# A change to a kernel

A Trainium2 kernel in raw Bass. Each change is traced through the code before it is run; then its result is given, and at the end why.

## The inputs

From the reference program:

~~~python
D_MODEL = 2048
BATCH = 1
SEQ = 256
DEPTH = 1
D_MIX = D_MODEL
D_POOL = D_MIX // 4
D_HYENA = 3 * D_MIX // 8
D_GMLP = D_MIX - D_POOL - D_HYENA
POOL_WINDOWS = (2, 4, 8, 16)
N_POOL_GROUPS = len(POOL_WINDOWS)
POOL_GROUP_DIM = D_POOL // N_POOL_GROUPS
HYENA_GROUP_DIM = 128
N_HYENA_GROUPS = D_HYENA // HYENA_GROUP_DIM
FILTER_BANDS = 16
FILTER_EMB = 1 + 2 * FILTER_BANDS
FILTER_HIDDEN = 64
DECAY_TARGET = 1e-2
FAST_DECAY_PCT = 0.3
SLOW_DECAY_PCT = 1.5
CHUNK = 128
GMLP_HEAD_DIM = 128
N_GMLP_HEADS = D_GMLP // GMLP_HEAD_DIM
D_IN_PROJ = D_POOL + 3 * D_HYENA + 2 * D_GMLP
D_FF = 5632
CONV_WIDTH = 3
RMS_EPS = 1e-6
LN_EPS = 1e-5
CHUNK_2 = 64
N_MEM = 256
NORM_EPS = 1e-6
NEG_INF = -1e30
A_HEADS = 8
A_HEAD_DIM = 128
A_WIDTH = A_HEADS * A_HEAD_DIM
A_LEFT_CHUNKS = 8
A_BAND = (A_LEFT_CHUNKS + 1) * CHUNK_2
REL_CLIP = 128
B_HEADS = 16
B_HEAD_DIM = 64
B_WIDTH = B_HEADS * B_HEAD_DIM
DECAY_LORA = 64
ICLR_LORA = 64
GN_EPS = 64e-5
C_HEADS = 4
C_HEAD_DIM = 256
def setup_inputs(seed=0):
    out = dict(first_inputs(seed))
    for name, value in second_inputs(seed + 1).items():
        if name != "x":
            out[name + "_2"] = value
    return out
def setup_inputs(seed=0):
    import zlib
    import numpy as np
    out = dict(_drawn_inputs(seed))
    spreads = {}
    factors = {'pool_b': 5.084,
     'hy_short_b': 6.621,
     'hy_filt_freq1': 8.0,
     'hy_filt_freq2': 8.0,
     'gm_ln_g': 2.891,
     'gm_ln_b': 7.042,
     'ffn_conv_b': 4.235,
     'a_q_g_2': 8.0,
     'a_k_g_2': 8.0,
     'b_mu_w_2': 64.0,
     'b_k_k_2': 64.0,
     'b_k_a_2': 12.271,
     'b_ln_b_2': 22.113,
     'mem_norm_g_2': 8.0,
     'c_q_g_2': 8.0,
     'c_k_g_2': 8.0,
     'a_rel_bias_2': 8.0,
     'b_w2_2': 5.691,
     'b_ln_w_2': 4.678}
    for name, (base, spread) in spreads.items():
        noise = np.random.default_rng([zlib.crc32(name.encode()), seed]).standard_normal(out[name].shape)
        drawn = base * np.exp(spread * noise) if base else spread * noise
        out[name] = jnp.asarray(drawn.astype(out[name].dtype))
    for name, factor in factors.items():
        out[name] = (out[name] * factor).astype(out[name].dtype)
    return out
~~~

## The kernel

This version passes the check below. Parts that the changes do not touch are left out, as marked.

~~~python
from contextlib import ExitStack, contextmanager
from itertools import count
import numpy as np
import concourse.bass as bass
from concourse import mybir
ALU = mybir.AluOpType
ACT = mybir.ActivationFunctionType
F32 = mybir.dt.float32
F32R = mybir.dt.float32r
AX_X = mybir.AxisListType.X
P = 128
T = 256
# ... lines 13 to 15 left out
D_HY = HY * P
FF_TILES = 5632 // P
FF_HALF = FF_TILES // 2
CHUNK = 64
NCH = T // CHUNK
# ... lines 21 to 29 left out
RING = 4
# ... lines 31 to 51 left out
NPAR = _at
# ... lines 53 to 62 left out
def const_tables():
# ... lines 64 to 66 left out
    eye = (r == c)
# ... lines 68 to 76 left out
def hyena_tables():
# ... lines 78 to 87 left out
    tt = np.linspace(0.0, 1.0, T, dtype=f32)[:, None]
# ... lines 89 to 94 left out
    decay = np.exp(-(tt * np.abs(deltas)[None, :]).astype(np.float64)).astype(f32)
    decay = decay.reshape(P, 2, D_HY)
# ... lines 97 to 122 left out
        before = {k: base.get(k, 0) + extra.get(k, 0) for k in keys}
# ... lines 124 to 132 left out
def build(nc, a):
    out_ap = a["out"]
    with ExitStack() as ctx:
# ... lines 136 to 139 left out
        banks = [ctx.enter_context(nc.psum_tensor(f"bank{i}", [P, 512], F32)) for i in range(8)]
# ... lines 141 to 144 left out
        par = sb("par", [P, NPAR])
# ... lines 146 to 154 left out
        def place(name, shape, at, dt=F32):
# ... lines 156 to 175 left out
        decay = place("decay", [P, 2, D_HY], 70 * K)
# ... lines 177 to 224 left out
        bd = {}
        at = 40 * K
# ... lines 227 to 233 left out
        decay_c = [place(f"m_decay{j}", [P, NCH, 1], 71 * K + 32 * j) for j in range(2)]
# ... lines 235 to 237 left out
        at = 80 * K
# ... lines 239 to 256 left out
        S = place("S", [P, 2, CHUNK], at)
        SA = place("SA", [P, 2, CHUNK], 19 * K)
        S_dec = place("S_dec", [P, CHUNK], at + 1024)
# ... lines 260 to 290 left out
        psum_for_dve = sem("psum_for_dve")
        psum_for_act = sem("psum_for_act")
# ... lines 293 to 296 left out
        dve_step = sem("dve_step")
# ... lines 298 to 338 left out
        def con_(name):
            s, n = CC[name]
            return con[:, s:s + n]
# ... lines 342 to 345 left out
        HALVES = (slice(0, 64), slice(64, P))
        STATE = (2, 6)
        OUT = (6, 2)
        def b64(bank):
            return banks[bank][:, 0:NCH * CHUNK].rearrange("p (c t) -> p c t", c=NCH)
        def upper64(bank):
            return banks[bank][:, T:T + NCH * CHUNK].rearrange("p (c t) -> p c t", c=NCH)
        def out_of(h):
            return banks[OUT[h]][HALVES[h], T:2 * T]
        def bcast(ap2d, n):
            return ap2d.unsqueeze(1).broadcast_to([P, n, ap2d.shape[1]])
# ... lines 357 to 359 left out
        def _(pool):
# ... lines 361 to 374 left out
            for c in range(4):
                cs = slice(4 * c, 4 * c + 4)
                pool.dma_start(memx[:, cs, :], a["memT"][:, cs, :]).then_inc(mem_in[c], 16)
# ... lines 378 to 383 left out
        def _(pe):
            n = Counts(pe)
            slots = count()
            def mm(out, lhsT, rhs, start=True, stop=True):
                return pe.matmul(out, lhsT, rhs, start=start, stop=stop, skip_group_check=True)
# ... lines 389 to 415 left out
            def from_dve(k=1):
                pe.wait_ge(dve_for_pe, n.next("dve", k))
            def from_act(k=1):
                pe.wait_ge(act_for_pe, n.next("act", k))
            def norm_sums(*accs, k=2):
# ... lines 421 to 424 left out
                m.then_inc(psum_for_act, 1)
# ... lines 426 to 430 left out
            mm(banks[3][0:64, 0:T], fw1[:, :], feat[:, :]).then_inc(psum_for_dve, 1)
# ... lines 432 to 434 left out
            mm(banks[3][0:64, 0:T], fw2[:, :], fh[3][:, :]).then_inc(psum_for_dve, 1)
# ... lines 436 to 438 left out
            def filter_products(c, *qs):
                for q in qs:
                    mm(banks[LAST_FILTER[c][q]][:, 0:384], by_parity(fh[3][:, :])[:, c, :],
                       fw3[:, q * 384:(q + 1) * 384]).then_inc(psum_for_dve, 1)
# ... lines 443 to 450 left out
            for tab, src in ((0, f_sum), (1, f_bwd)):
                for odd in range(2):
                    for c in range(2):
                        if tab and odd:
                            pe.wait_ge(even_kept, c + 1)
                        mm(banks[FILTER_BANKS[tab][odd][c]][:, 0:384], dft[:, tab, odd, 0:P],
                           src[:, odd, c * 384:(c + 1) * 384]).then_inc(psum_for_dve if odd else psum_for_act, 1)
# ... lines 458 to 461 left out
            for c in range(2):
                for half in range(2):
# ... lines 464 to 467 left out
                    m.then_inc(psum_for_act, 1)
# ... lines 469 to 471 left out
            for i, (f, c) in enumerate(((0, 0), (0, 1), (1, 0), (1, 1))):
# ... lines 473 to 479 left out
                m.then_inc(psum_for_dve, 1)
            group(0, h_hi, h_lo)
            from_dve(3)
            for j in range(HY):
# ... lines 484 to 487 left out
                if j % 2:
                    m.then_inc(psum_for_dve, 1)
            from_act()
            for j in range(HY):
                m = mm(banks[6][:, 0:T], con_("ones"), gv[:, j, :], j == 0, j == HY - 1)
            m.then_inc(psum_for_dve, 1)
            group(1, h_hi, h_lo)
            from_act()
            for j in range(HY):
                m = mm(banks[7][:, 0:T], con_("ones"), gsq[:, j, :], j == 0, j == HY - 1)
            m.then_inc(psum_for_act, 1)
            group(0, h_hi, h_lo)
            from_dve()
            for e in range(HY):
                for c in range(2):
                    i = 2 * c + e % 2
                    m = pe.transpose(banks[3 + e // 2][:, i * P:(i + 1) * P], gv[:, e, c * P:(c + 1) * P],
                                     con_("ident"))
                if e % 2:
                    m.then_inc(psum_for_act, 1)
# ... lines 508 to 510 left out
            for e in range(HY):
# ... lines 512 to 514 left out
                if e % 2:
                    m.then_inc(psum_for_dve, 1)
# ... lines 517 to 519 left out
            m.then_inc(psum_for_dve, 1)
# ... lines 521 to 525 left out
            tiles_in = [n.next("dve") for _ in range(8)]
            in_order = (dve_for_pe, tiles_in[1::2])
            def mean_square():
                pe.wait_ge(dve_for_pe, tiles_in[7])
                for t in range(2):
                    m = mm(banks[2][:, 0:T], con_("ones"), acc_x[:, t, :], t == 0, t == 1)
                m.then_inc(psum_for_act, 1)
            for half in range(2):
# ... lines 534 to 538 left out
                for q in range(4):
# ... lines 540 to 544 left out
                    for u in range(11):
# ... lines 546 to 551 left out
                        for kk in range(2):
                            for t in range(4):
                                o = p2(pair[t // 2])[:, t % 2, :]
                                wh, wl = wh4[:, kk, t * P:(t + 1) * P], wl4[:, kk, t * P:(t + 1) * P]
                                rh, rl = m_hi[:, 2 * u + kk, :], m_lo[:, 2 * u + kk, :]
                                mm(o, wh, rh, u == 0 and kk == 0 and t % 2 == 0, False)
                                mm(o, wh, rl, False, False)
                                m = mm(o, wl, rh, False, u == 10 and kk == 1 and t % 2 == 1)
# ... lines 560 to 562 left out
            ident = con_("ident")
            def channel_sums(src, bank=7):
                for s in range(2):
                    m = mm(banks[bank][:, 0:T], con_("ones"), src[:, s, :], s == 0, s == 1)
                m.then_inc(psum_for_act, 1)
# ... lines 568 to 570 left out
            def lora_products(*heads_):
                for j in heads_:
# ... lines 573 to 575 left out
                    mm(banks[5 + j % 2][:, 0:T], lora[64:128, j * P:(j + 1) * P], lt[64:128, :])\
                        .then_inc(psum_for_act, 1)
# ... lines 578 to 582 left out
            def values_turned(g):
# ... lines 584 to 590 left out
                m.then_inc(psum_for_act, 1)
# ... lines 592 to 596 left out
            group(MEM_BANKS[3], mh_hi, mh_lo, after={1: key_sums})
            group(MEM_BANKS[4], mh_hi, mh_lo, after={0: lora_and_keys, 1: lambda: lora_products(0, 1),
                                                     2: lambda: lora_products(2, 3), 3: lambda: lora_products(4, 5)})
            group(MEM_BANKS[5], mh_hi, mh_lo, after={0: lambda: lora_products(6, 7), 1: lambda: values_turned(0)})
# ... lines 601 to 621 stand in the diff
                if half != 1:
                    if k % 4 == 0:
                        pe.wait_ge(bank_read[bank], n.now(("fill", bank)))
                        n.next(("fill", bank))
# ... lines 626 to 629 left out
                for kk in {None: range(4), 0: range(2), 1: range(2, 4)}[half]:
                    for t in range(2):
                        wh = w_hi[slot][:, kk, t * P:(t + 1) * P]
                        wl = w_lo[slot][:, kk, t * P:(t + 1) * P]
                        rh, rl = hi[:, (k % 4) * UK + kk, :], lo[:, (k % 4) * UK + kk, :]
                        mm(o[:, t, :], wh, rh, k % 4 == 0 and kk == 0 and t == 0, False)
                        mm(o[:, t, :], wh, rl, False, False)
                        m = mm(o[:, t, :], wl, rh, False, k % 4 == 3 and kk == 3 and t == 1)
# ... lines 638 to 650 left out
                    two_halves(ones_r).then_inc(qk_sums, 1)
            def chain_of(w):
                def sa_of(c):
                    return SA[:, c % 2, :] if c else w["SA0"][:, 0, :]
# ... lines 655 to 677 stand in the diff
                        hs = HALVES[h]
# ... lines 679 to 684 stand in the diff
                state, output, solve = chain_of(chains[1 - g % 2])
                m = {name: of(t) for name, t in bd.items()}
                a_ = lambda hs, c: small["a"][hs, c * CHUNK:(c + 1) * CHUNK]
                v_ = lambda hs, c: small["v"][hs, c * CHUNK:(c + 1) * CHUNK]
                units(0)
                from_dve()
# ... lines 691 to 701 stand in the diff
                t.then_inc(psum_for_act, 1)
                units(1)
                if chain:
# ... lines 705 to 722 stand in the diff
                    from_dve()
# ... lines 724 to 732 stand in the diff
                units(3)
                if chain:
                    from_dve()
# ... lines 736 to 746 stand in the diff
                if chain:
                    from_dve()
# ... lines 749 to 767 stand in the diff
                from_dve()
                for i, o in enumerate((0, P, 2 * P)):
                    t = pe.transpose(banks[7][:, i * P:(i + 1) * P], prb[:, o:o + P], ident)
                t.then_inc(psum_for_act, 1)
                units(6)
                if chain:
                    from_dve()
# ... lines 775 to 781 stand in the diff
                mm(banks[5][:, 0:P], av_t[:, 0, :], prt[:, 0:P])
                mm(banks[5][:, P:T], av_t[:, 0, :], prt[:, P:T], True, False)
                mm(banks[5][:, P:T], av_t[:, 1, :], prt[:, T:T + P], False, True).then_inc(psum_for_dve, 1)
# ... lines 785 to 791 stand in the diff
                    units(8)
                    if chain:
                        squares_sum()
                    from_act(2)
# ... lines 796 to 800 left out
            def squares_sum():
                from_dve()
                mm(banks[5][:, 0:T], head_r[:, :], g_hi[:, :], True, False)
                mm(banks[5][:, 0:T], head_r[:, :], g_lo[:, :], False, True).then_inc(psum_for_act, 1)
            def last_chain(units):
# ... lines 806 to 829 left out
                output(3).then_inc(psum_for_act, 1)
# ... lines 831 to 848 left out
            def scores(h):
# ... lines 850 to 854 left out
                m.then_inc(psum_for_dve, 1)
            def weights_turned(h):
# ... lines 857 to 863 left out
                m.then_inc(psum_for_act, 1)
            def attended(h):
# ... lines 866 to 870 left out
                m.then_inc(psum_for_dve, 1)
# ... lines 872 to 911 left out
        def _(sp):
            sp.dma_start(par[:, 0:KT], a["par"][:, 0:KT]).then_inc(gain_in, 16)
            for s in range(RING):
# ... lines 915 to 918 left out
                cs = slice(4 * s + 2 * (s == 0), 4 * s + 4)
                sp.dma_start(x[:, cs, :], a["xT"][:, cs, :]).then_inc(x_in[s], 16)
            sp.dma_start(con[:, :], a["con"]).then_inc(tab_in, 16)
            sp.dma_start(par[:, KT:NPAR], a["par"][:, KT:NPAR]).then_inc(tab_in, 16)
            at = RING
            for first, units in ((RING, FIRST_BLOCK - RING), (MEM_AT, 12), (FIRST_BLOCK, U_LORA), (MEM_AT + 12, 20),
                                 (FIRST_BLOCK + U_LORA, U_RA + U_C), (MEM_AT + U_MEM, U_MERGE + U_OUT)):
                with sp.Fori(0, units // RING) as i:
                    for s in range(RING):
                        sp.wait_ge(split_done, i * RING + (at + s - RING + 1))
# ... lines 929 to 937 left out
        def _(act):
# ... lines 939 to 942 left out
            def copy(out, in_, scale=1.0):
                return act.activation(out, in_, ACT.Copy, scale=scale)
            def split():
# ... lines 946 to 950 left out
                copy(w_hi[slot][:, :, :], raw[slot][:, :, :]).then_inc(hi_done, 1)
# ... lines 952 to 956 left out
            def psum(k=1):
                act.wait_ge(psum_for_act, n.next("psum", k))
            def from_dve(k=1):
                act.wait_ge(dve_for_act, n.next("dve", k))
            def to_pe(ins):
                ins.then_inc(act_for_pe, 1)
            def to_dve(ins):
                ins.then_inc(act_for_dve, 1)
            def squares(src, sq, arrived):
                for c in range(4):
                    act.wait_ge(arrived[c], 16)
                    cs = slice(4 * c, 4 * c + 4)
# ... lines 969 to 972 left out
            def high_halves(f, hi, with_units=False, quarters=range(4)):
                for c in quarters:
                    if with_units:
                        split()
                    cs = slice(4 * c, 4 * c + 4)
# ... lines 978 to 989 left out
            for quarters in ((0,), (1, 2), (3,), ()):
                split()
                for c in quarters:
                    cs = slice(4 * c, 4 * c + 4)
# ... lines 994 to 999 left out
            copy(head_r[:, :], con_("head_ones")).then_inc(ones_rounded, 1)
# ... lines 1001 to 1113 left out
            def memory_high(q, u):
                if q == 1 and u < 4:
                    cs = slice(4 * u, 4 * u + 4)
# ... lines 1117 to 1145 left out
            def keys_kept(g):
                b = mem_bank(g)
                to_pe(act.activation(msq[:, :, :], b, ACT.Square))
                copy(mk[:, 2 * g:2 * g + 2, :], b).then_inc(bank_read[MEM_BANKS[g]], 1)
# ... lines 1150 to 1153 left out
            def values_kept(g):
                copy(cpair[:, :, :], mem_bank(4 + g)).then_inc(bank_read[MEM_BANKS[4 + g]], 1)
            def values_turned(g):
                psum()
                to_pe(copy(mvt[:, :, g * 2 * P:(g + 1) * 2 * P], banks[2][:, :].rearrange("p (c t) -> p c t", c=2)))
# ... lines 1159 to 1166 left out
            to_dve(act.activation(root3[:, :], root3[:, :], ACT.Sqrt, bias=con_("eps12"), scale=1.0 / D))
# ... lines 1168 to 1186 left out
            copy(lx[:, 1:257], p2(1)[:, 0, :]).then_inc(bank_read[1], 1)
# ... lines 1188 to 1195 left out
            act.activation(spare[:, 0:1], con_("eps6"), ACT.Sigmoid)
# ... lines 1197 to 1209 left out
            to_dve(copy(spare[:, 1:2], yall[:, 0, 0:1]))
# ... lines 1211 to 1222 left out
            def flat(t):
                return t[:, :, :].rearrange("p c t -> p (c t)")
            def keep(dst, src):
                psum()
                to_pe(copy(flat(dst), src[:, 0:NCH * CHUNK]))
            ep4 = small["ep"][:, :].rearrange("p (c t) -> p c t", c=NCH)
            def heads(k, g, par):
# ... lines 1230 to 1233 left out
                if k == 3:
                    copy(small["pr"][:, 1:257], p2(0)[:, 0, :])
                    copy(small["pk"][:, 1:257], p2(0)[:, 1, :]).then_inc(bank_read[0], 1)
                if k == 7:
                    act.wait_ge(keys_ready, n.next("keys"))
                    to_dve(copy(s_hi[:, :, :], sqrk[:, :, :]))
                    copy(small["pv"][:, 1:257], p2(1)[:, 0, :])
# ... lines 1241 to 1244 left out
                if k == 11:
# ... lines 1246 to 1248 left out
                    copy(qk[:, :, :], p2(0)).then_inc(bank_read[0], 1)
                if k == 13:
                    act.wait_ge(qk_sums, n.now("qk"))
                    to_dve(act.activation(flat(qr), banks[7][:, :], ACT.Sqrt, bias=con_("eps6"), scale=1.0 / P))
                    cg_ = yall[:, 8 + g, :]
                    cg4 = cg_.rearrange("p (c t) -> p c t", c=NCH)
                    rate = float(np.exp(-0.5))
                    act.activation(decay_c[par][:, :, :], cg4[:, :, CHUNK - 1:CHUNK], ACT.Exp, scale=-rate)
                    act.activation(ep4[:, :, 1:65], cg4, ACT.Exp, scale=-rate)
                    to_dve(act.activation(small["en"][:, :], cg_, ACT.Exp, scale=rate))
                if k == 15:
                    to_pe(copy(avf[:, :], p2(1)[:, 0, :]))
                    to_dve(act.activation(az[:, :], p2(1)[:, 1, :], ACT.Tanh, scale=0.5))
            def queries(k):
                split()
                if k % 4 == 3:
# ... lines 1265 to 1267 left out
                    copy(cqs[:, 2 * h:2 * h + 2, :], p2(b)).then_inc(bank_read[b], 1)
            def late(units, par, chain=True, tail=False):
                w = chains[par]
                psum()
                copy(flat(w["Vt"]), banks[7][:, T:2 * T])
                to_pe(copy(flat(av_t), banks[7][:, 0:T]))
                units(0)
# ... lines 1275 to 1281 stand in the diff
                from_dve()
                act.activation(prb[:, 0:P], prb[:, 0:P], ACT.Exp, bias=stat[:, 2:3], accum_out=stat[:, 4:5])
                to_dve(act.activation(prb[:, P:3 * P], prb[:, P:3 * P], ACT.Exp, bias=stat[:, 3:4],
# ... lines 1285 to 1291 stand in the diff
                keep(bd["Nt"], banks[4])
                units(4)
                keep(bd["b3"], banks[4])
                psum()
                to_pe(copy(prt[:, :], banks[7][:, 0:3 * P]))
# ... lines 1297 to 1303 stand in the diff
                units(7)
                if tail:
                    output_root()
                    for k in range(8, 11):
# ... lines 1308 to 1321 left out
            def squared_outputs():
                psum()
                for h in range(2):
                    act.activation(small["gsq"][HALVES[h], :], out_of(h), ACT.Square)
                for h in range(2):
                    act.activation(g_hi[HALVES[h], :], out_of(h), ACT.Square)
                copy(small["o"][HALVES[0], :], out_of(0))
                to_dve(copy(small["o"][HALVES[1], :], out_of(1)))
            def output_root():
                psum()
                to_dve(act.activation(small["groot"][:, :], banks[5][:, 0:T], ACT.Sqrt, bias=con_("eps_gn"),
# ... lines 1333 to 1347 left out
            def query_roots(h):
                psum()
                act.activation(croots[:, h, :], banks[7][:, 0:T], ACT.Sqrt, bias=con_("eps6"), scale=1.0 / (2 * P))\
# ... lines 1351 to 1361 left out
            def weights_kept(h):
                psum()
                to_pe(copy(flat(cpt[h]), banks[4][:, :]))
            def y_high(c):
                to_dve(copy(ya_hi[:, 4 * c:4 * c + 4, :], yall[:, 4 * c:4 * c + 4, :]))
# ... lines 1367 to 1373 left out
            act.activation(spare[:, 0:1], con_("eps6"), ACT.Exp)
# ... lines 1375 to 1382 left out
            act.activation(spare[:, 0:1], con_("eps6"), ACT.Exp)
# ... lines 1384 to 1404 left out
            with n.loop(4, land(36) | {"unit": 36, "dve": 2, ("fill", 0): 6, ("fill", 1): 6}) as i:
                for j in range(2):
# ... lines 1407 to 1415 left out
                    to_dve(copy(mg_hi[:, bass.ds(i * 4 + 2 * j, 2), :], macc[:, :, :], 0.5))
# ... lines 1417 to 1419 left out
        def _(dve):
# ... lines 1421 to 1432 left out
            def psum(k=1):
                dve.wait_ge(psum_for_dve, n.next("psum", k))
            def from_act(k=1):
                dve.wait_ge(act_for_dve, n.next("act", k))
            def step(ins):
                ins.then_inc(dve_step, 1)
                n.next("step")
            def settle():
                dve.wait_ge(dve_step, n.now("step"))
            def to_pe(ins):
                ins.then_inc(dve_for_pe, 1)
                n.next("to_pe")
# ... lines 1445 to 1455 left out
            def tt(out, x_, y_, op):
                return dve.tensor_tensor(out, x_, y_, op)
            def stt(out, x_, s, y_, op0, op1):
                return dve.scalar_tensor_tensor(out, x_, s, y_, op0, op1)
            def ts(out, x_, s0, s1=None, op0=ALU.mult, op1=None):
                return dve.tensor_scalar(out, x_, s0, s1, op0) if op1 is None else \
                    dve.tensor_scalar(out, x_, s0, s1, op0, op1)
# ... lines 1463 to 1473 left out
            def normalised(src, gain, f, hi, lo, rt, with_units=False, quarters=range(4)):
# ... lines 1475 to 1479 left out
                for c in quarters:
# ... lines 1481 to 1484 left out
                    cs = slice(4 * c, 4 * c + 4)
# ... lines 1486 to 1542 left out
            def hyena(p):
# ... lines 1544 to 1550 left out
                last = taps([dst[:, j + s, :] for s in range(2)], b, [col("hy_w", 2 * p + s) for s in range(2)],
# ... lines 1552 to 1592 left out
            for tab, dst in enumerate((k_re, k_im)):
                for c in range(2):
                    dve.wait_ge(even_kept, 2 * tab + c + 1)
                    psum()
                    cs = slice(c * 384, (c + 1) * 384)
# ... lines 1598 to 1608 left out
            for i, (f, c) in enumerate(((0, 0), (0, 1), (1, 0), (1, 1))):
                psum()
                zr, zi = (banks[3 + 2 * (i % 2) + k][:, 0:384] for k in range(2))
                cs = slice(c * 384, (c + 1) * 384)
# ... lines 1613 to 1780 left out
            def memory_low(q, u):
# ... lines 1782 to 1785 left out
                for c in range(4):
# ... lines 1787 to 1792 left out
                    if (q, u) == MEM_LOW[c]:
                        cs = slice(4 * c, 4 * c + 4)
# ... lines 1795 to 1842 left out
            step(ts(root3[:, :], banks[2][:, 0:T], 1e-6))
# ... lines 1844 to 1860 left out
            to_act(stt(lt[:, :], lt[:, :], col("mu_wa"), lx[:, 1:T + 1], ALU.mult, ALU.add))
# ... lines 1862 to 1864 left out
            ep4 = small["ep"][:, :].rearrange("p (c t) -> p c t", c=NCH)
            def residual_normed(ts_):
                for t in ts_:
                    step(stt(x[:, t, :], x[:, t, :], col("norm_final", t), root2[:, :], ALU.mult, ALU.mult))
            a4, b4_ = (t.rearrange("p g (c t) -> p (g c) t", t=CHUNK)
                        for t in (yall[:, 8:16, :], ping[:, :, :]))
            def prefix(k):
                src, dst = ((a4, b4_), (b4_, a4))[k % 2]
                s = 1 << k
                step(tt(dst[:, :, s:CHUNK], src[:, :, s:CHUNK], src[:, :, 0:CHUNK - s], ALU.add))
                step(dve.tensor_copy(dst[:, :, 0:s], src[:, :, 0:s]))
                settle()
            def c4(t):
                return t.rearrange("p (c t) -> p c t", c=NCH)
            def flat(t):
                return t[:, :, :].rearrange("p c t -> p (c t)")
            sm = small
            shift = lambda t: (sm[t][:, 0:T], sm[t][:, 1:T + 1])
            ident4 = bcast(con_("ident64"), NCH)
            def rw_of(g):
                return lambda c: col("rwkv", g * RW_COLS + c)
            def keys_of(g):
# ... lines 1887 to 1894 left out
                step(stt(sm["r"][:, :], sm["t0"][:, :], rw(MU_R), now, ALU.mult, ALU.add))
                step(stt(sm["k0"][:, :], sm["k2"][:, :], rw(MU_K), nowk, ALU.mult, ALU.add))
                settle()
                step(ts(sm["kk"][:, :], sm["k0"][:, :], rw(K_K)))
                step(ts(sm["t0"][:, :], icl_g, 1.0, rw(K_A), ALU.subtract, ALU.mult))
                settle()
                step(tt(sm["sq"], sm["kk"][:, :], sm["kk"][:, :], ALU.mult))
                step(stt(sm["k2"][:, :], sm["t0"][:, :], 1.0, sm["k0"][:, :], ALU.add, ALU.mult))
                settle()
                stt(sm["rk"], sm["r"][:, :], rw(R_K), sm["k2"][:, :], ALU.mult, ALU.mult)\
                    .then_inc(keys_ready, 1)
                n.next("keys")
            def heads(k, g, par):
                w = chains[par]
# ... lines 1909 to 1912 left out
                if k == 8:
# ... lines 1914 to 1918 left out
                    read(stt(sm["k0"][:, :], sm["k0"][:, :], 1.0, p2(1)[:, 1, :], ALU.add, ALU.mult), 1)
                    settle()
                    step(stt(sm["v"][:, :], sm["t0"][:, :], rw_of(g)(MU_V), now, ALU.mult, ALU.add))
                if k == 10:
                    dve.wait_ge(head_sums, n.next("sums"))
                    to_act(ts(sm["sq"], banks[7][:, 0:T], 1e-24, None, ALU.max))
                    settle()
                    tt(sm["rk"], banks[7][:, T:2 * T], sm["v"][:, :], ALU.mult).then_inc(sums_read, 1)
                if k == 11:
# ... lines 1928 to 1930 left out
                    step(tt(sm["kk"][:, :], sm["kk"][:, :], sm["sq"], ALU.mult))
# ... lines 1932 to 1934 left out
                    step(tt(sm["t0"][:, :], sm["kk"][:, :], icl_g, ALU.mult))
                if k == 13:
# ... lines 1937 to 1939 left out
                    step(dve.tensor_copy(flat(w["bon"]), sm["rk"]))
                    step(dve.tensor_copy(flat(w["bz"]), sm["k0"][:, :]))
                    from_act(2)
                    step(stt(c4(sm["a"][:, :]), c4(sm["kk"][:, :]), -1.0, ep4[:, :, 0:CHUNK], ALU.mult, ALU.mult))
                    step(tt(bd["b"][:, :, :], c4(sm["t0"][:, :]), c4(sm["en"][:, :]), ALU.mult))
                    step(tt(bd["k"][:, :, :], c4(sm["k2"][:, :]), c4(sm["en"][:, :]), ALU.mult))
                    to_pe(tt(w["r"][:, :, :], c4(sm["r"][:, :]), ep4[:, :, 1:CHUNK + 1], ALU.mult))
# ... lines 1947 to 1951 left out
                return yall[:, bass.ds(i, 1), :].rearrange("p o t -> p (o t)")
            def chain_of(par):
                w, decay = chains[par], decay_c[par]
                def first_state():
# ... lines 1956 to 1966 stand in the diff
                        sent(tt(SA[hs, c % 2, :], banks[STATE[h]][hs, 0:CHUNK], w["SA0"][hs, c, :], ALU.add))
                def state(c):
                    psum()
                    settle()
                    for h, sent in ((0, step), (1, to_pe)):
                        hs = HALVES[h]
                        sent(stt(S[hs, (c + 1) % 2, :], banks[STATE[h]][hs, 0:CHUNK], decay[hs, c, :], S_dec[hs, :],
# ... lines 1974 to 1978 left out
            def normed_output(g, par):
                w = chains[par]
# ... lines 1981 to 1984 left out
                step(ts(sm["gk"][:, :], sm["gk"][:, :], rw_of(g)(LN_W), rw_of(g)(LN_B), ALU.mult, ALU.add))
                settle()
                step(tt(sm["gk"][:, :], sm["gk"][:, :], flat(w["bon"]), ALU.add))
                settle()
                step(stt(y_tile(g + 8), sm["gk"][:, :], 0.5, flat(w["bz"]), ALU.mult, ALU.mult))
            def prepares(g):
                return lambda k: heads(k, g, g % 2)
            def late(units, g, par, chain=True, prepare=None):
                w = chains[par]
                first_state, solved, state = chain_of(1 - par)
                from_act()
                read(stt(az[:, :], az[:, :], 1.0, p2(1)[:, 1, :], ALU.add, ALU.mult), 1)
# ... lines 1997 to 1999 left out
                step(tt(bd["Nt"][:, :, :], b64(3), bcast(con_("upper_in"), NCH), ALU.mult))
                step(tt(bd["Kt"][:, :, :], b64(5), bcast(con_("upper"), NCH), ALU.mult))
                psum()
                step(tt(bd["N"][:, :, :], b64(4), bcast(con_("lower_in"), NCH), ALU.mult))
                to_pe(tt(bd["No"][:, :, :], b64(4), bcast(con_("lower_out"), NCH), ALU.mult))
                settle()
                to_pe(tt(bd["Q"][:, :, :], bd["Nt"][:, :, :], ident4, ALU.add))
                step(dve.reciprocal(flat(qr), flat(qr)))
                settle()
                step(stt(qk[:, 0, :], qk[:, 0, :], col("aq_g"), qr[:, 0, :], ALU.mult, ALU.mult))
# ... lines 2010 to 2015 stand in the diff
                units(0)
                units(1)
                if chain:
                    state(1)
                settle_pe()
# ... lines 2021 to 2026 stand in the diff
                dve.wait_ge(bias_used, n.now("bias") + 1)
                step(dve.memset(prb[0:64, 64:P], NEG))
                to_pe(dve.memset(prb[0:64, P + 192:3 * P], NEG))
# ... lines 2030 to 2034 left out
                to_act(ts(stat[:, 2:4], stat[:, 0:2], -1.0))
                if chain:
                    solved(2)
# ... lines 2038 to 2050 stand in the diff
                step(ts(prb[:, 0:P], prb[:, 0:P], stat[:, 6:7]))
                to_pe(ts(prb[:, P:3 * P], prb[:, P:3 * P], stat[:, 7:8]))
                units(4)
                if chain:
# ... lines 2055 to 2057 left out
                to_pe(tt(bd["F"][:, :, :], bd["F"][:, :, :], b64(3), ALU.add))
# ... lines 2059 to 2061 left out
                to_pe(tt(bd["F"][:, :, :], bd["F"][:, :, :], b64(3), ALU.add))
                psum()
                dve.wait_ge(bank_read[1], n.now(("fill", 1)))
                step(stt(y_tile(g), banks[5][:, 0:T], 0.5, az[:, :], ALU.mult, ALU.mult))
# ... lines 2066 to 2071 left out
                if prepare:
                    for k in range(8, 13):
                        units(k)
                    if chain:
                        normed_output(g - 1, 1 - par)
# ... lines 2077 to 2079 left out
                first_state, solved, state = chain_of(par)
# ... lines 2081 to 2089 left out
                normed_output(g - 1, 1 - par)
# ... lines 2091 to 2097 left out
                normed_output(g, par)
# ... lines 2099 to 2147 left out
            def query_scaled(h):
# ... lines 2149 to 2151 left out
                for s in range(2):
                    q = cqs[:, 2 * h + s, :]
                    m = stt(q, q, col("cq_g", s), croots[:, h, :], ALU.mult, ALU.mult)
                    (step(m) if s == 0 else m.then_inc(query_normed, 1))
            def largest():
# ... lines 2157 to 2160 left out
                to_act(ts(cstat[:, 2:4], cstat[:, 0:2], -1.0 / 16))
            def softmax():
# ... lines 2163 to 2165 left out
                step(ts(cp[:, 0, :], cp[:, 0, :], cstat[:, 6:7]))
                to_pe(ts(cp[:, 1, :], cp[:, 1, :], cstat[:, 7:8]))
            def y_low_quarter(c, sent=step):
                from_act()
                cs = slice(4 * c, 4 * c + 4)
# ... lines 2171 to 2249 left out
def lay_out(v):
# ... lines 2251 to 2285 left out
    par = np.zeros((P, NPAR), np.float32)
    def put(name, cols, at=0):
# ... lines 2288 to 2317 left out
    dft, feat, decay, inv = hyena_tables()
# ... lines 2319 to 2347 left out
~~~

## The check

Each version is built for the chip and then run in the instruction-level simulator with its race detector on. The run must end, and the outputs must be finite and agree with the reference within bounds. A version can fail by a data race, a semaphore race, a deadlock, NaN or inf, wrong values, a read of memory that it has not written, or a refusal by the build. The simulator fills memory that was never written with NaN and refuses most reads of bytes that still belong to an earlier tile.

## Change 1, to the kernel above

~~~diff
--- before.py
+++ after.py
@@ -601,21 +601,22 @@
             group(MEM_BANKS[6], mh_hi, mh_lo, after={1: lambda: values_turned(1)})
             group(MEM_BANKS[7], mh_hi, mh_lo, after={1: lambda: values_turned(2)})
             def product(out, lhs, rhs):
-                return lambda hs, c: mm(out[hs, c, :], lhs(hs, c), rhs(hs, c))
+                return lambda g, c: mm(out[HALVES[g], c, :], lhs(HALVES[g], c), rhs(HALVES[g], c))
+            def across(out, lhs, rhs):
+                return lambda g, c: mm(out[HALVES[1 - g], c, :], lhs(HALVES[g], c), rhs(HALVES[g], c))
             def of(t):
                 return lambda hs, c: t[hs, c, :]
             def eye(hs, c):
                 return con_("ident64")[hs, :]
             def less_mean(hs, c):
                 return con_("center")[hs, hs]
-            def corners(*products):
-                n_, last = len(products), [None] * len(products)
-                for j in range(n_):
-                    turns = [(j, 0), ((j + 1) % n_, 1)]
-                    for c in range(NCH):
-                        for i, h in (turns if j == 0 else turns[::-1]):
-                            last[i] = products[i](HALVES[h], c)
+            def turn(*items):
+                for c in range(NCH):
+                    last = [p(g, c) for p, g in items]
                 return last
+            def corners(p, q):
+                turn((p, 0), (q, 1))
+                return turn((p, 1), (q, 0))
             part_slot = []
             def part(k, half=None, hi=h_hi, lo=h_lo, banks_of=(0, 1, 0, 1)):
                 bank = banks_of[k // 4]
@@ -655,23 +656,17 @@
                 def state(c):
                     for h in range(2):
                         hs = HALVES[h]
-                        mm(banks[STATE[h]][hs, 0:CHUNK], w["Bt"][hs, c, :], sa_of(c)[hs, :], True, False)
-                    for h in range(2):
-                        hs = HALVES[h]
-                        t = mm(banks[STATE[h]][hs, 0:CHUNK], w["Kk"][hs, c, :], w["Vt"][hs, c, :], False, True)
+                        t = mm(banks[STATE[h]][hs, 0:CHUNK], w["Bt"][hs, c, :], sa_of(c)[hs, :])
                     t.then_inc(psum_for_dve, 1)
                 def output(c):
                     cs = slice(c * CHUNK, (c + 1) * CHUNK)
                     for h in (1, 0):
                         hs = HALVES[h]
-                        mm(out_of(h)[:, cs], sa_of(c)[hs, :], w["BKb"][hs, c, :], True, False)
+                        t = mm(out_of(h)[:, cs], sa_of(c)[hs, :], w["BKb"][hs, c, :], False, not c)
                     if c:
                         for h in (1, 0):
                             hs = HALVES[h]
-                            mm(out_of(h)[:, cs], S[hs, c % 2, :], w["r"][hs, c, :], False, False)
-                    for h in (1, 0):
-                        hs = HALVES[h]
-                        t = mm(out_of(h)[:, cs], w["Vt"][hs, c, :], w["BKk"][hs, c, :], False, True)
+                            t = mm(out_of(h)[:, cs], S[hs, c % 2, :], w["r"][hs, c, :], False, True)
                     return t
                 def solve(c):
                     for h in range(2):
@@ -679,6 +674,9 @@
                         t = mm(banks[STATE[h]][hs, 0:CHUNK], w["sol"][hs, c, :], S[hs, c % 2, :])
                     t.then_inc(psum_for_dve, 1)
                 return state, output, solve
+            def values_out(w):
+                return lambda g, c: mm(out_of(1 - g)[:, c * CHUNK:(c + 1) * CHUNK], w["Vt"][HALVES[g], c, :],
+                                       w["BKk"][HALVES[g], c, :], c == 0, False)
             def late(units, g):
                 w = chains[g % 2]
                 chain = g > 0
@@ -691,11 +689,13 @@
                 if chain:
                     state(0)
                     output(0)
-                p, q = corners(product(b64(3), m["b"], a_), product(b64(5), m["k"], a_))
+                nt, kt = product(b64(3), m["b"], a_), across(b64(5), m["k"], a_)
+                n_, vt = product(b64(4), a_, m["b"]), across(upper64(7), v_, less_mean)
+                turn((nt, 0), (kt, 0), (n_, 1), (vt, 1))
+                p, q, r, _ = turn((nt, 1), (kt, 1), (n_, 0), (vt, 0))
                 p.then_inc(psum_for_dve, 1)
                 q.then_inc(psum_for_dve, 1)
-                p, q = corners(product(b64(4), a_, m["b"]), product(upper64(7), v_, less_mean))
-                p.then_inc(psum_for_dve, 1)
+                r.then_inc(psum_for_dve, 1)
                 from_act()
                 for c in range(2):
                     t = pe.transpose(banks[7][:, c * P:(c + 1) * P], avf[:, c * P:(c + 1) * P], ident)
@@ -705,18 +705,23 @@
                     from_dve()
                     solve(1)
                 from_dve()
-                p, q = corners(product(b64(3), m["Nt"], m["N"]), product(b64(4), m["N"], m["Nt"]))
+                n2, n2t = product(b64(3), m["Nt"], m["N"]), product(b64(4), m["N"], m["Nt"])
+                kk = across(upper64(5), m["k"], eye)
+                turn((n2, 0), (kk, 0), (n2t, 1))
+                p, _, q = turn((n2, 1), (kk, 1), (n2t, 0))
                 p.then_inc(psum_for_act, 1)
                 q.then_inc(psum_for_act, 1)
                 from_dve()
                 from_act()
-                p, q = corners(product(b64(5), m["Kt"], of(w["Vt"])), product(b64(7), m["b"], eye))
+                p, q = corners(across(b64(5), m["Kt"], of(w["Vt"])), product(b64(7), m["b"], of(w["r"])))
                 p.then_inc(psum_for_act, 1)
-                q.then_inc(psum_for_act, 1)
+                q.then_inc(psum_for_dve, 1)
                 from_act(2)
-                p, q = corners(product(b64(3), m["b1"], m["Q"]), product(b64(4), m["b2"], m["b1"]))
-                p.then_inc(psum_for_dve, 1)
-                q.then_inc(psum_for_act, 1)
+                n4, q2 = product(b64(4), m["b2"], m["b1"]), product(b64(3), m["b1"], m["Q"])
+                turn((n4, 1), (q2, 0))
+                p, q = turn((n4, 0), (q2, 1))
+                p.then_inc(psum_for_act, 1)
+                q.then_inc(psum_for_dve, 1)
                 units(2)
                 from_dve()
                 if chain:
@@ -724,9 +729,13 @@
                     state(1)
                     output(1)
                 from_dve()
-                from_act(3)
-                p, q = corners(product(b64(3), m["b3"], m["Q"]), product(b64(4), a_, eye))
+                from_act(2)
+                q4, at = product(b64(3), m["b3"], m["Q"]), product(b64(4), a_, eye)
+                bkk = across(upper64(5), m["k"], of(w["r"]))
+                turn((q4, 0), (bkk, 0), (at, 1))
+                p, r, q = turn((q4, 1), (bkk, 1), (at, 0))
                 p.then_inc(psum_for_dve, 1)
+                r.then_inc(psum_for_dve, 1)
                 q.then_inc(psum_for_act, 1)
                 mm(banks[7][:, 0:P], qk[:, 0, 0:P], qk[:, 1, 0:P])
                 mm(banks[7][:, P:P + T], qk[:, 0, P:T], qk[:, 1, :]).then_inc(psum_for_dve, 1)
@@ -736,11 +745,15 @@
                     solve(2)
                 from_dve()
                 from_act()
-                p, q = corners(product(b64(3), m["No"], m["Q"]), product(b64(4), m["Q"], m["No"]))
+                mt, mn = product(b64(3), m["No"], m["Q"]), product(b64(4), m["Q"], m["No"])
+                kv = across(upper64(5), of(w["Kk"]), of(w["Vt"]))
+                turn((mt, 0), (kv, 0), (mn, 1))
+                p, q, r = turn((mt, 1), (kv, 1), (mn, 0))
                 p.then_inc(psum_for_dve, 1)
-                q.then_inc(psum_for_act, 1)
-                from_dve()
-                p, q = corners(product(b64(5), m["Q"], m["At"]), product(b64(7), m["Q"], m["AkV"]))
+                q.then_inc(psum_for_dve, 1)
+                r.then_inc(psum_for_act, 1)
+                from_dve()
+                p, q = corners(product(b64(3), m["Q"], m["At"]), product(b64(7), m["Q"], m["AkV"]))
                 p.then_inc(psum_for_act, 1)
                 q.then_inc(psum_for_act, 1)
                 units(4)
@@ -749,19 +762,15 @@
                     state(2)
                     output(2)
                 from_dve()
-                from_act()
+                from_act(2)
                 p, q = corners(product(b64(3), m["b2"], m["b1"]), product(b64(4), m["b1"], m["b2"]))
                 p.then_inc(psum_for_act, 1)
                 q.then_inc(psum_for_act, 1)
-                from_act(2)
-                p, q = corners(product(b64(5), m["b"], of(w["r"])), product(b64(7), m["k"], of(w["r"])))
-                p.then_inc(psum_for_dve, 1)
-                q.then_inc(psum_for_dve, 1)
                 units(5)
                 if chain:
                     from_dve()
                     solve(3)
-                from_act(2)
+                from_act(3)
                 p, q = corners(product(b64(3), m["N"], m["F"]), product(b64(4), m["Nt"], m["N"]))
                 p.then_inc(psum_for_dve, 1)
                 q.then_inc(psum_for_act, 1)
@@ -775,7 +784,7 @@
                     output(3).then_inc(psum_for_act, 1)
                 from_dve()
                 from_act()
-                p, q = corners(product(b64(3), m["b3"], m["F"]), product(b64(4), m["k"], eye))
+                p, q = corners(product(b64(3), m["b3"], m["F"]), product(b64(4), m["b"], eye))
                 p.then_inc(psum_for_dve, 1)
                 q.then_inc(psum_for_act, 1)
                 from_act()
@@ -785,7 +794,9 @@
                 units(7)
                 from_dve()
                 from_act()
-                p, q = corners(product(b64(3), m["Y"], m["F"]), product(b64(4), m["F"], m["Kt"]))
+                sol, sa0 = product(b64(3), m["Y"], m["F"]), product(b64(4), m["F"], m["Kt"])
+                turn((sol, 0), (values_out(w), 0), (sa0, 1), (values_out(w), 1))
+                p, q = turn((sol, 1), (sa0, 0))
                 p.then_inc(psum_for_act, 1)
                 q.then_inc(psum_for_act, 1)
                 if g < HEADS_A - 1:
@@ -1275,7 +1286,7 @@
                 keep(bd["b1"], banks[3])
                 keep(bd["b2"], banks[4])
                 keep(bd["AkV"], banks[5])
-                keep(w["Bt"], banks[7])
+                copy(flat(w["Kk"]), banks[5][:, T:2 * T])
                 keep(bd["b3"], banks[4])
                 units(1)
                 keep(bd["At"], banks[4])
@@ -1285,7 +1296,7 @@
                                       accum_out=stat[:, 5:6]))
                 units(2)
                 keep(bd["b1"], banks[4])
-                keep(bd["Y"], banks[5])
+                keep(bd["Y"], banks[3])
                 keep(bd["Kt"], banks[7])
                 units(3)
                 keep(bd["N"], banks[3])
@@ -1297,7 +1308,7 @@
                 units(5)
                 if chain:
                     squared_outputs()
-                keep(w["Kk"], banks[4])
+                keep(w["Bt"], banks[4])
                 units(6)
                 keep(w["sol"], banks[3])
                 keep(w["SA0"], banks[4])
@@ -1956,11 +1967,12 @@
                     psum()
                     for h, sent in ((0, step), (1, to_pe)):
                         hs = HALVES[h]
-                        sent(ts(S[hs, 1, :], banks[STATE[h]][hs, 0:CHUNK], decay[hs, 0, :]))
+                        sent(stt(S[hs, 1, :], banks[STATE[h]][hs, 0:CHUNK], decay[hs, 0, :], w["Kk"][hs, 0, :],
+                                 ALU.mult, ALU.add))
                 def solved(c):
                     settle_pe()
                     if c < NCH - 1:
-                        step(ts(S_dec[:, :], S[:, c % 2, :], decay[:, c, :]))
+                        step(stt(S_dec[:, :], S[:, c % 2, :], decay[:, c, :], w["Kk"][:, c, :], ALU.mult, ALU.add))
                     psum()
                     for h, sent in ((0, step), (1, to_pe)):
                         hs = HALVES[h]
@@ -2010,6 +2022,8 @@
                 to_pe(stt(qk[:, 1, :], qk[:, 1, :], col("ak_g"), qr[:, 1, :], ALU.mult, ALU.mult))
                 if chain:
                     solved(1)
+                psum()
+                step(tt(w["BKb"][:, :, :], b64(7), bcast(con_("upper_eq"), NCH), ALU.mult))
                 settle_pe()
                 psum()
                 to_pe(tt(bd["Q"][:, :, :], bd["Q"][:, :, :], b64(3), ALU.add))
@@ -2021,6 +2035,8 @@
                 psum()
                 to_pe(tt(bd["Q"][:, :, :], bd["Q"][:, :, :], b64(3), ALU.add))
                 psum()
+                step(tt(w["BKk"][:, :, :], upper64(5), bcast(con_("upper_eq"), NCH), ALU.mult))
+                psum()
                 dve.wait_ge(bias_in, 16 * n.next("bias"))
                 stt(prb[:, :], banks[7][:, 0:3 * P], float(P) ** -0.5, bias_t[:, :], ALU.mult, ALU.add)\
                     .then_inc(bias_used, 1)
@@ -2038,13 +2054,12 @@
                 psum()
                 step(dve.tensor_copy(bd["b2"][:, :, :], b64(3)))
                 to_pe(tt(bd["F"][:, :, :], b64(3), ident4, ALU.add))
+                psum()
+                step(tt(w["Kk"][:, :, :], upper64(5), decay_c[par][:, :, :].broadcast_to([P, NCH, CHUNK]), ALU.mult))
                 units(2)
                 units(3)
                 if chain:
                     state(2)
-                psum(2)
-                step(tt(w["BKb"][:, :, :], b64(5), bcast(con_("upper_eq"), NCH), ALU.mult))
-                step(tt(w["BKk"][:, :, :], b64(7), bcast(con_("upper_eq"), NCH), ALU.mult))
                 from_act()
                 step(dve.reciprocal(stat[:, 6:8], stat[:, 4:6]))
                 settle()
~~~

### Trace

1. Hunks in order.
   - PE helpers: `product` takes a half index, `across` writes the other half, and `turn`/`corners` set the order.
   - `state` loses the Kk·Vt product. `output` uses start=False throughout, and `values_out` supplies the opening product in `out_of`, banks 2 and 6.
   - PE `late`, first part: Kt goes across to bank 5. `kk` goes to upper bank 5. b·r goes to bank 7 and increments psum_for_dve. n4 precedes q2, and one `from_act(3)` becomes `from_act(2)`.
   - PE `late`, second part: `bkk` goes to upper bank 5 beside q4, and `kv` to upper bank 5 beside mt. Q·At moves from bank 5 to bank 3. The old b·r/k·r pair goes, b·eye replaces k·eye, and `values_out` joins the last turn.
   - ACT: `copy(flat(w["Kk"]), ...)` without an increment replaces the early Bt keep. Y is kept from bank 3 and Bt later from bank 4.
   - DVE: the state updates add `w["Kk"]`. BKb, BKk and scaled Kk each get a `psum()`, and the old `psum(2)` goes.

2. Halves. Is the head swap consistent? `vt` and `kt` put head g on half 1-g. `across(b64(5), m["Kt"], of(w["Vt"]))` reads swapped halves and writes back to the head's own half. `kv` does the same with `kk`. `values_out(g)` reads half g (head 1-g) and writes `out_of(1 - g)`. The algebra closes: decay·(bank + S) + decay·KV is what `first_state`, `solved` and `state` form.

3. Flags on banks 2 and 6. `values_out` has start at c == 0, which clears the bits of bank 2 half 1 and bank 6 half 0. Trips c = 1..3 then overwrite clear columns, and `output` adds. `state` and `solve` use starts in bank 2 half 0 and bank 6 half 1, which are other quadrants. The Trainium skill's PSUM page gives the zero region as bank × quadrants written, so the sums survive. The old outputs are read by ACT in `squared_outputs` before `keep(w["Bt"], banks[4])`, whose increment PE waits for before the last turn. This closes.

4. psum_for_act counts.
   - PE sends, up to sa0: av transposes, n2, n2t, AkV, n4, at, mn, Y, Kt, the two b2/b1 squares, Nt·N, prt, output(3), b·eye, sol, sa0.
   - ACT takes, up to SA0: Vt/av, b1, b2, AkV, b3, At, b1, Y, Kt, N, Nt, b3, prt, squared_outputs, Bt, sol, SA0.
   - These agree one for one. The Kk copy reads upper bank 5 after n2t's increment, which follows kk's last matmul.

5. psum_for_dve counts after the first three. PE sends [solve 1], b·r, q2, [state 1], q4, bkk, scores, [solve 2], mt, kv, [state 2]. DVE takes solved(1), BKb, Q, state(1), Q, BKk, bias, solved(2), b2/F, Kk, state(2). These agree, so no deadlock comes from them.

6. dve_for_pe counts are needed for bank reuse.
   - DVE `to_pe` in `late`, from No to the last F: D1 No, D2 Q+identity, D3 qk, [solved 1], D4 Q+=, [state 1], D5 Q+=, D6 memset of prb, [solved 2], D7 F, then [state 2], D8 prb, [solved 3], D9 F, D10 F.
   - PE `from_dve()`, from n2 on: before n2 (D1), before AkV (D2), after `units(2)` (D3), [chain], before q4 (D4), [chain, solve(2)], before mt (D5), before Q·At (D6), [chain, state(2)], before b2/b1 (D7). Then come prb transposes (D8), b3·F (D9) and the last turn (D10), with the chain waits between.
   - From n2 on, ten plain waits meet ten plain increments. The chain waits fall at the same positions, with state(1) before D5 and solved(2) between D6 and D7. Lines 2030 to 2034 are left out, but an extra increment there would break this match.

7. Bank 5, first reuse. `kk` writes after D1, and DVE's Kt read precedes No. `bkk` writes after D4 and A5 (the b3 keep). The ACT read of AkV and the Kk copy both precede that keep. This closes.

8. Bank 5, second reuse. May `kv` overwrite upper bank 5 while DVE still reads `bkk`?
   - DVE order is `to_pe(tt(bd["Q"]...))` (D5), `psum()`, then `step(tt(w["BKk"][:, :, :], upper64(5), ...))`.
   - PE waits `from_dve()` = D5 and `from_act()` = the At keep, then issues `turn((mt, 0), (kv, 0), (mn, 1))`.
   - D5 fires before the BKk read starts, and the At keep waits on nothing from DVE that follows BKk.
   - `units(3)` on PE cannot depend on later DVE units. DVE's `units(2)` stands after the wait for mt, and its `units(1)` before D5.
   - Nothing orders the read of `upper64(5)` before kv's write of the same bytes.

9. Bank 3. Q·At now goes to `b64(3)`.
   - mt in bank 3 is read by `step(dve.tensor_copy(bd["b2"]..., b64(3)))` and `to_pe(tt(bd["F"]..., b64(3), ident4, ALU.add))`, which is D7.
   - PE issues `corners(product(b64(3), m["Q"], m["At"]), ...)` after the single `from_dve()` that meets D6. D6 tells that scores were read out of bank 7, not that the `b2` copy and the `F` add have read mt.
   - The D7 wait comes later, before b2/b1. The write and the two reads of bank 3 are therefore unordered. The previous version wrote bank 5 here.
   - Bad timing would also give wrong b2 and F, or a TensorE write against a VectorE read on one bank and quadrant, which the Trainium skill's PSUM page names a collision.

10. Bank 7. b·r is read into BKb before D4, and the scores are written after D4, so this is ordered. Q·AkV in bank 7 follows D6, after the bias read. `w["Kk"]` is overwritten by DVE only after kv's increment. The rows that `first_state` and `solved` read under `if chain:` belong to the other parity.

11. Weighing. The counts match and the algebra holds, so a hang or a plain wrong formula is unlikely. Two reuses lack a wait: kv over bkk in bank 5 (D5 precedes the read), and Q·At over mt in bank 3 (D6 precedes the read). Both occur in every `late`, whatever the schedule, and the bank 5 case is met first. The race detector is expected to report a data race in PSUM before values are compared.

Verdict before the run: it fails with a data race (chance of passing: 7 in 100).

### Result

The version failed with a data race.

~~~text
PsumBankConflict: PSUM bank conflict (core 0): PE WRITE(bank5) and the earlier DVE READ(bank5) both use PSUM bank 5, partitions 64-95, and nothing orders them: the earlier instruction is DVE instruction #1158 and engine PE is only synchronized with DVE instructions through #1157.
Prior Instruction I-21406 : DVE TensorTensor wait:S[psum_for_dve]>=33 out=[dt.float32@m_BKk0_142_set:[[256, 128], [1, 256]]] in=[dt.float32@bank5_set+256:[[512, 128], [1, 256]], dt.float32@con_set+448:[[900, 128], [0, 4], [1, 64]]] op=AluOpType.mult  update:S[dve_step]++1
Current Instruction I-7029 :  PE Matmult out=[dt.float32@bank5_set+33024:[[512, 64], [1, 64]]] in=[dt.float32@m_Vt0_136_set:[[256, 64], [1, 64]], dt.float32@m_Kk0_138_set:[[256, 64], [1, 64]]] start_tensor_calc=True stop_tensor_calc=True tile_size=(64, 64) tile_position=(0, 64) 
~~~

## Trying a fix

Step 8 found this: DVE #1158 reads `bank5_set+256` into `m_BKk0`, `kv` overwrites it, and PE knows DVE only through #1157, the `Q` add. The BKk read must precede that increment. Step 9's bank 3 reuse needs the `F` increment before Q·At.

~~~diff
--- before.py
+++ after.py
@@ -753,5 +753,5 @@
                 q.then_inc(psum_for_dve, 1)
                 r.then_inc(psum_for_act, 1)
-                from_dve()
+                from_dve(3 if chain else 2)
                 p, q = corners(product(b64(3), m["Q"], m["At"]), product(b64(7), m["Q"], m["AkV"]))
                 p.then_inc(psum_for_act, 1)
@@ -759,8 +759,6 @@
                 units(4)
                 if chain:
-                    from_dve()
                     state(2)
                     output(2)
-                from_dve()
                 from_act(2)
                 p, q = corners(product(b64(3), m["b2"], m["b1"]), product(b64(4), m["b1"], m["b2"]))
@@ -2033,8 +2031,7 @@
                     state(1)
                 settle_pe()
-                psum()
+                psum(2)
+                step(tt(w["BKk"][:, :, :], upper64(5), bcast(con_("upper_eq"), NCH), ALU.mult))
                 to_pe(tt(bd["Q"][:, :, :], bd["Q"][:, :, :], b64(3), ALU.add))
-                psum()
-                step(tt(w["BKk"][:, :, :], upper64(5), bcast(con_("upper_eq"), NCH), ALU.mult))
                 psum()
                 dve.wait_ge(bias_in, 16 * n.next("bias"))
~~~

The BKk read now stands before the increment that `kv` waits for, and Q·At waits for the `F` add, the last read of mt. The moved waits keep their totals: D6, solved(2) and D7 with a chain, D6 and D7 without. Everything D7 needs from PE after D6, `solve(2)` and mt, is issued earlier, so a deadlock is unlikely. The left-out lines 2030 to 2034 and a further bank reuse hidden behind this one remain the risk. Chance of passing: 75 in 100.

The patched version passed the check.

The run confirms that the patched version passes the check; it was not run on a chip. The moved BKk read and the moved PE waits each supply a missing order. They also order more than the two reuses need: the `Q` add and mt now follow the BKk read, and Q·AkV also waits for the `F` add, which of these two products only Q·At needs. The count `3 if chain else 2` assumed that left-out lines 2030 to 2034 send PE nothing. No run tested the bank 3 hunk alone.

## Why change 1 failed

The rule, from the PSUM page of the Trainium skill: a TensorE write and a VectorE read of one bank and quadrant must be ordered. Before the change nothing wrote kv, and BKk was read from bank 7. Q·At went to `b64(5)`, away from mt.

A chip can be harmed: nothing keeps the two apart, and the PSUM page says overlap raises a collision and corrupts reads. Kv could also replace the products before they are read.

The trace in hindsight. Steps 8 and 9 decided it, and both hold. The first run bears out step 8. The recounts hold: from n2 on, ten plain PE waits against ten DVE increments, and, up to sa0, 17 psum_for_act sends against 17 takes.

Step 6 depended on the left-out lines 2030 to 2034 adding no increment. They stay unseen, and the patched version rests on the same count.

Step 9 named a second fault, sound from the code, but no run reported it: the first run stopped earlier, and the patched version already waits for D7 before it writes `b64(3)`.

To carry over. When a product is moved into a PSUM bank and quadrant that another engine reads or writes, match a wait that the writer makes before the write, directly or through a chain of waits, to a specific increment, and check that this increment comes with or after that access, not merely after the instruction before it.
